# A change to a kernel

A Trainium2 kernel in raw Bass. Each change is traced through the code before it is run; then its result is given, and at the end why.

## The inputs

From the reference program:

~~~python
D_MODEL = 1024
BATCH = 1
SEQ = 256
DEPTH = 2
MEM_LEN = 256
GROUP_WIDTH = D_MODEL // 2
D_MIX = 3 * GROUP_WIDTH
MOBA_HEAD_DIM = 64
MOBA_HEADS = GROUP_WIDTH // MOBA_HEAD_DIM
MOBA_BLOCK = 256
MOBA_TOPK = 3
MOBA_Q_CHUNK = 16
HGRN_HEAD_DIM = 128
HGRN_HEADS = GROUP_WIDTH // HGRN_HEAD_DIM
HGRN_CHUNK = 64
MEM_HEAD_DIM = 128
MEM_HEADS = GROUP_WIDTH // MEM_HEAD_DIM
ROPE_THETA = 500000.0
ROPE_DIM = MOBA_HEAD_DIM // 4
NORM_EPS = 1e-6
IN_COLS = 3 * GROUP_WIDTH + 3 * GROUP_WIDTH + GROUP_WIDTH + D_MIX
CHUNK = 64
RMS_EPS = 1e-6
DN_HEADS = 4
DN_DK = 128
DN_DV = 128
DN_CONV = 4
DN_QKV = 2 * DN_HEADS * DN_DK + DN_HEADS * DN_DV
DN_VAL = DN_HEADS * DN_DV
RET_HEADS = 4
RET_DK = 128
RET_DV = 128
RET_QK = RET_HEADS * RET_DK
RET_VAL = RET_HEADS * RET_DV
ROPE_BASE = 10000.0
GN_EPS = 1e-5
POOL_WINDOWS = (2, 4, 8, 16)
POOL_GROUPS = 4
POOL_GROUP = 128
POOL_WIDTH = POOL_GROUPS * POOL_GROUP
N_BRANCH = 3
D_FF = -(-8 * D_MODEL // (3 * 256)) * 256
def setup_inputs(seed=0):
    out = dict(first_inputs(seed))
    for name, value in second_inputs(seed + 1).items():
        if name != "x":
            out[name + "_2"] = value
    return out
def setup_inputs(seed=0):
    import zlib
    import numpy as np
    out = dict(_drawn_inputs(seed))
    spreads = {}
    factors = {'moba_q_norm': 8.0,
     'moba_k_norm': 8.0,
     'hgrn_o_norm': 3.495,
     'mem_norm_g': 8.0,
     'mem_q_norm': 8.0,
     'mem_k_norm': 8.0,
     'hgrn_lb_logits': 3.122,
     'dn_out_norm_2': 3.759,
     'ret_out_norm_2': 3.28}
    for name, (base, spread) in spreads.items():
        noise = np.random.default_rng([zlib.crc32(name.encode()), seed]).standard_normal(out[name].shape)
        drawn = base * np.exp(spread * noise) if base else spread * noise
        out[name] = __import__('jax').numpy.asarray(drawn.astype(out[name].dtype))
    for name, factor in factors.items():
        out[name] = (out[name] * factor).astype(out[name].dtype)
    return out
~~~

## The kernel

This version passes the check below. Parts that the changes do not touch are left out, as marked.

~~~python
import numpy as np
import concourse.bass as bass
from concourse import mybir
from contextlib import ExitStack
P = 128
S = 256
TT = S // P
D = 1024
KD = D // P
DEPTH = 2
G = D // 2
MEM = 256
# ... lines 13 to 20 left out
SLOTS = 4
# ... lines 22 to 113 left out
GROUPS_2 = [("RQ", KD), ("RK", KD), ("Q", KD), ("K", KD), ("V", KD), ("RV", KD), ("PU", KD), ("RG", KD), ("DZ", KD)] \
    + [(f"G{j}", KD) for j in (2, 3, 4, 5, 0)] + [(f"BP{j}", NH) for j in range(2)] + [(f"BR{j}", NH) for j in range(2)] \
    + [("G1", KD)] + [(f"BD{j}", NH) for j in range(2)] \
    + [("M0", KD), ("M1", KD)] + [(f"F{j}", KD) for j in range(FF_G)] + [("E0", KF), ("E1", KF)]
GROUPS = [(f"A{l}.{g}", k) for l in range(DEPTH) for g, k in GROUPS_1] + [(f"B{l}.{g}", k) for l in range(DEPTH) for g, k in GROUPS_2]
GROUP_NO = {g: n for n, (g, _) in enumerate(GROUPS)}
# ... lines 120 to 123 left out
COL_2.update({f"G{j}": 4616 + 512 * j for j in range(6)})
BA_COL = 2048
def weight_units():
    out = []
    for g, (_, k) in enumerate(GROUPS):
# ... lines 129 to 135 left out
UNITS = weight_units()
SPLIT_MIX = {f"B{l}.{g}" for l in range(DEPTH) for g in COL_2}
SPLIT_A = {f"A{l}.{g}" for l in range(DEPTH) for g, _ in GROUPS_1}
BRANCHES = {f"B{l}.B{b}{j}" for l in range(DEPTH) for b in "PRD" for j in range(2)}
RING_MIX = SPLIT_MIX | BRANCHES
SPLIT = SPLIT_A | RING_MIX | {f"B{l}.{g}" for l in range(DEPTH) for g in ["M0", "M1"] + [f"F{j}" for j in range(FF_G)] + ["E0", "E1"]}
MIX_HI = 2
MIX_UNITS = {l: [u for u, (g, _, _) in enumerate(UNITS) if GROUPS[g][0] in RING_MIX and GROUPS[g][0][1] == str(l)] for l in range(DEPTH)}
AHEAD = 2
PART_K = 2
PARTS = [(u, k, min(PART_K, nk - k)) for u, (g, _, nk) in enumerate(UNITS) if GROUPS[g][0] in SPLIT for k in range(0, nk, PART_K)]
def halves_until(u):
    return sum(-(-nk // PART_K) for _, _, nk in UNITS[:u + 1])
def parts_until(u):
    return sum(1 for v, _, _ in PARTS if v <= u)
# ... lines 151 to 154 left out
def last_unit(group):
    return max(u for u, (g, _, _) in enumerate(UNITS) if g == GROUP_NO[group])
def first_unit(group):
    return min(u for u, (g, _, _) in enumerate(UNITS) if g == GROUP_NO[group])
def mixer_program(nc, w, out):
    F = mybir.dt.float32
# ... lines 161 to 165 left out
    with ctx:
        def sb(name, shape, dt=F):
            return ctx.enter_context(nc.sbuf_tensor(name, shape, dt))
        def sem(name):
            return ctx.enter_context(nc.semaphore(name))
        wt = sb("wt", [P, SLOTS, UNIT_K, F32_COLS])
        wt_byte = nc.sbuf_base - 4 * SLOTS * UNIT_K * F32_COLS
# ... lines 173 to 175 left out
        x = sb("x", [P, TT, D])
# ... lines 177 to 204 left out
        def region(at, *shape):
            n = int(np.prod(shape))
            assert at + n <= ARENA
            v = arena[:, at:at + n]
            if len(shape) == 1:
                return v
            names = "abcd"[:len(shape)]
            return v.rearrange(f"p ({' '.join(names)}) -> p {' '.join(names)}",
                               **{c: s for c, s in zip(names[:-1], shape[:-1])})
        R1 = {g: 1024 * n for n, g in enumerate(["QH", "FH", "IH", "QA", "KA", "VA", "QM", "Z0", "Z1", "Z2", "KM", "VM"])}
# ... lines 215 to 222 left out
        a_QT, a_KT, a_S, a_PT, a_o, a_hi = take(2048), take(1024), take(3072), take(3072), take(1024), take(2048)
        assert at <= ARENA, at
        mem_hat = region(a_memh, TT, KD, P)
        mem_s = region(a_memT, TT, KD, P)
        dtmp, etmp = region(a_memT, NH, S), region(a_memT + 1024, NH, S)
        qs, ks, cum = region(a_qs, NH, S), region(a_ks, NH, S), region(a_B, NH, S)
        qmul = [region(a_qm + 512 * i, NH, P) for i in range(2)]
        kmul = [region(a_km + 512 * i, NH, P) for i in range(2)]
        ks_back = region(a_km + 1024, NH, P)
        flips, both_st = region(a_lo, 2 * P), region(a_lo + 2 * P, NH, P)
# ... lines 233 to 238 stand in the diff
        xs = region(a_S, TT, D)
        sq = region(R1["KA"], 2048)
        o_tmp = region(a_o, TT, G)
        km_sq, qm_sq, z_sig = region(R1["Z0"], 8, P), region(a_S, 8, P), region(R1["KM"], TT, G)
        qk_sq = region(R1["Z0"], 2048)
        names_2 = ["Q", "K", "V", "DZ", "RQ", "RK", "RV", "RG", "PU", "G0", "G1", "G2", "G3", "G4", "G5"]
# ... lines 245 to 267 left out
        g_mp, g_fp = region(b_e + 2048, D), region(b_gf, D)
        pw = region(b_pw, 4, P)
        late_turns = region(b_turn, 4 * P)
        def turn(n):
            v = early_turns[:, (n - 1) * P:n * P] if n < 3 else late_turns[:, (n - 3) * P:(n - 2) * P]
            return v[:, None, :].to_broadcast([P, NH, P])
        xs2 = region(b_e, TT, D)
# ... lines 275 to 279 left out
        wt_rest = nc.alloc_sbuf_tensor_at("wt_rest", [P, SLOTS, UNIT_K, F32_COLS], FR, offset=wt_byte)
        wt_hi = [part(f"wt_hi{i}", [b_x + 2048, b_c + 1024, b_ml, b_kt][i], UNIT_K, F32_COLS) for i in range(SLOTS)]
# ... lines 282 to 288 left out
        mem_hi, mem_rest = part("mem_hi", a_PT, TT, KD, P), part("mem_rest", a_memT, TT, KD, P)
# ... lines 290 to 297 left out
        mres = region(R2["Q"], TT, D)
# ... lines 299 to 301 left out
        sum_hi = [part(f"sum_hi{j}", R2[f"G{4 + j}"], TT, 4, P) for j in range(2)]
        sum_rest = [part(f"sum_rest{j}", R2[f"G{2 + j}"], TT, 4, P) for j in range(2)]
        def reg(blk, g):
            return region((R1 if blk == "A" else R2)[g], TT, F32_COLS)
        def heads(v, n=NH):
            return v.rearrange("p t (h d) -> p (t h) d", h=n)
        gp = ctx.enter_context(nc.psum_tensor("gp", [P, 4, F32_COLS], F))
# ... lines 309 to 314 stand in the diff
        step_read = [sem(f"step_read{i}") for i in range(4)]
        pow_asked, pow_given = sem("pow_asked"), sem("pow_given")
        v_chain, a_chain = sem("v_chain"), sem("a_chain")
        out_done = sem("out_done")
        w_rounded, w_split = sem("w_rounded"), sem("w_split")
        named = {}
        pow_widths = []
        def sig(name):
            if name not in named:
                named[name] = sem(name)
            return named[name]
        def computed(step):
            return step_done, STEP_NO[step] + 1
        def read_out(step):
            return step_read[STEP_NO[step] % 4], STEP_NO[step] // 4 + 1
        def bank(step, *dims):
            v = mp[:, STEP_NO[step] % 4]
            if len(dims) == 2:
                n = dims[0] * dims[1]
                return v[:, 0:n].rearrange("p (a b) -> p a b", a=dims[0])
            return v[:, 0:dims[0]] if dims else v
        def group_bank(group, t):
            return gp[:, 2 * (GROUP_NO[group] % 2) + t]
        def summed(group):
            return w_used, halves_until(last_unit(group))
        def part_used(u, k):
            return w_used, halves_until(u - 1) + k // PART_K + 1
        def taken(group):
            return group_read[GROUP_NO[group] % 2], GROUP_NO[group] // 2 + 1
        def mixer_index(u):
            name = GROUPS[UNITS[u][0]][0]
            return MIX_UNITS[int(name[1])].index(u) if name in RING_MIX else None
        def first_index(u):
            return u - first_unit(f"A{GROUPS[UNITS[u][0]][0][1]}.KM")
        def rounded_part(u):
            if u == last_unit(f"A{DEPTH - 1}.O1"):
                return final_hi
            if GROUPS[UNITS[u][0]][0] in SPLIT_A:
                return out_hi[u % 2] if first_index(u) in (24, 25, 28, 29) else first_hi[u % 2]
            i = mixer_index(u)
            if i is None:
                return wt_hi[u % SLOTS]
            return wt_hi[i] if MIX_HI <= i < 2 * MIX_HI else mix_hi[i % MIX_HI]
        def rows_of(group, k, t):
            n = group[3:]
            if group in SPLIT_A and n in ("KM", "VM"):
                return mem_hi[:, t, k, :], mem_rest[:, t, k, :]
# ... lines 362 to 375 left out
            if n[0] == "F":
# ... lines 377 to 382 left out
        def group_banks(group):
            b = 2 * (GROUP_NO[group] % 2)
            return gp[:, b:b + 2, :]
# ... lines 386 to 389 left out
        def col(name, l):
            r0, k = COL_A[name]
            return cols[:, r0 + l * k:r0 + (l + 1) * k]
        def next_units(name):
            return [first_unit(name) + i for i in range(SLOTS)]
# ... lines 395 to 397 left out
        def unit_loads(u):
            g, k0, nk = UNITS[u]
            name = GROUPS[g][0]
            l, n = int(name[1]), name[3:]
            def piece(src, c0, width=F32_COLS, to=0):
                return (wt[:, u % SLOTS, 0:nk, to:to + width],
                        src[l, k0 * P:(k0 + nk) * P, c0:c0 + width].rearrange("(k p) n -> p k n", p=P))
            if name[0] == "A":
                if n in ("KM", "VM"):
                    return [piece(w["w_mem_kv"], 0 if n == "KM" else G)]
                if n[0] == "O":
                    return [piece(w["w_out"], G * int(n[1]))]
                return [piece(w["w_in"], COL_1[n])]
            if n in COL_2:
                return [piece(w["w_in_2"], COL_2[n])]
            j = int(n[-1]) if n[0] != "F" else int(n[1:])
            if n[0] == "B":
                return [piece(w[{"P": "w_branch_pool_2", "R": "w_branch_ret_2", "D": "w_branch_dn_2"}[n[1]]], G * j)]
            if n[0] == "M":
                return [piece(w["w_out_2"], G * j)]
            if n[0] == "F":
                return [piece(w["ffn_gate_2"], 256 * j, 256), piece(w["ffn_up_2"], 256 * j, 256, 256)]
            return [piece(w["ffn_down_2"], G * j)]
        slot_total = [0] * SLOTS
        unit_value = []
        for u in range(len(UNITS)):
            slot_total[u % SLOTS] += 16 * len(unit_loads(u))
            unit_value.append(slot_total[u % SLOTS])
# ... lines 426 to 434 stand in the diff
                                      ("lb", "hgrn_lb_logits"), ("pool_scale", "pool_scale_2")):
                        r0, k = COL_A[name]
                        sp.dma_start(small[r0:r0 + DEPTH * k, 0:P], w[src].rearrange("l (k p) -> (l k) p", p=P)).then_inc(loaded["rows"], 16)
                    sp.dma_start(small[0:TAP_ROWS, P:2 * P], w["dn_conv_2"].rearrange("l w (k p) -> (l w k) p", p=P)).then_inc(loaded["rows_b"], 16)
                    for name, src in (("ret_g", "ret_out_norm_2"), ("do_g", "dn_out_norm_2"), ("mq_g", "mem_q_norm"), ("mk_g", "mem_k_norm"),
                                      ("ho_g", "hgrn_o_norm")):
                        r0, k = COL_B[name]
                        sp.dma_start(small[r0:r0 + DEPTH * k, P:2 * P], w[src].rearrange("l (k p) -> (l k) p", p=P)).then_inc(loaded["rows_b"], 16)
                if u == SLOTS:
                    for c0, c1 in ((P, CONST_AT["cos"][0]), (CONST_AT["ret_decay"][0], CONST_AT["inv_freq"][0])):
                        sp.dma_start(const[:, c0:c1], w["shape_constants"][:, c0:c1]).then_inc(loaded["const"], 16)
                    c0 = LATER_AT["lower"][0]
                    sp.dma_start(flips, w["shape_constants"][:, c0:c0 + 2 * P]).then_inc(loaded["flips"], 16)
                    sp.dma_start(pos[:, :], w["positions"][0].rearrange("(t p) -> p t", p=P), allow_slow_non_contiguous=True).then_inc(loaded["gain1"], 16)
                    sp.dma_start(C("inv_freq"), w["shape_constants"][:, CONST_AT["inv_freq"][0]:CONST_COLS]).then_inc(loaded["gain1"], 16)
                    for l in range(DEPTH):
                        for dst, src in ((g_qk[:, l, 0], "moba_q_norm"), (g_qk[:, l, 1], "moba_k_norm"), (a_log[:, l], "dn_A_log_2"),
                                         (dt_bias[:, l], "dn_dt_bias_2")):
                            sp.dma_start(dst, w[src][l:l + 1].to_broadcast([P, dst.shape[1]])).then_inc(loaded["gain1"], 16)
                        sp.dma_start(w_ba[:, l], w["w_in_2"][l, :, BA_COL:BA_COL + 8].rearrange("(k p) n -> p k n", p=P)).then_inc(loaded["ba"], 16)
                if u >= SLOTS:
                    sp.wait_ge(w_used, halves_until(u - SLOTS))
                if u == last_unit(f"A{DEPTH - 1}.O1") + SLOTS:
                    c0 = LATER_AT["lower"][0]
                    sp.dma_start(lower, w["shape_constants"][:, c0:c0 + P]).then_inc(loaded["lower"], 16)
                if u == last_unit(f"A{DEPTH - 1}.O1") + 2 * SLOTS + 1:
                    c0 = LATER_AT["turn"][0]
                    for dst, c1 in ((early_turns, c0), (late_turns, c0 + 2 * P)):
                        sp.dma_start(dst, w["shape_constants"][:, c1:c1 + dst.shape[1]]).then_inc(loaded["masks"], 16)
                if u == last_unit(f"A{DEPTH - 1}.O1") + 2 * SLOTS:
                    c0, c1 = CONST_AT["cos"][0], CONST_AT["ret_decay"][0]
                    sp.dma_start(const[:, c0:c1], w["shape_constants"][:, c0:c1]).then_inc(loaded["const2"], 16)
                for dst, src in unit_loads(u):
                    sp.dma_start(dst, src).then_inc(w_loaded[u % SLOTS], 16)
            for t in range(TT):
                sp.wait_ge(sig("x_tile"), 2 * (3 * DEPTH) - TT + t + 1)
                sp.dma_start(out[0, t * P:(t + 1) * P, :], x[:, t, :]).then_inc(out_done, 16)
            sp.wait_ge(out_done, 16 * TT)
        @block.tensor
        def _(pe):
# ... lines 475 to 490 left out
            def split_part(n, t_range, tile_ready=None):
                u, k1, nk = PARTS[n]
                g, k0, _ = UNITS[u]
                group = GROUPS[g][0]
                hi, rest = rounded_part(u), wt_rest[:, u % SLOTS]
# ... lines 496 to 506 left out
                else:
                    for t in t_range:
                        if tile_ready is not None:
                            pe.wait_ge(*tile_ready(t))
# ... lines 511 to 517 left out
            def split_units(group, count, halfway=None, tile_ready=None):
                for _ in range(count):
                    u = state["unit"]
                    g, k0, _ = UNITS[u]
                    assert GROUPS[g][0] == group
                    state["unit"] += 1
                    if k0 == k_ends(group)[0] and g >= 2:
                        pe.wait_ge(group_read[g % 2], g // 2)
                    for n in range(parts_until(u - 1), parts_until(u)):
                        if halfway is not None and n > parts_until(u - 1):
                            halfway()
                        split_part(n, range(TT), tile_ready).then_inc(w_used, 1)
            def split_tail(count, between={}, signal=True, banks_of=None):
                first = state["unit"]
                state["unit"] += count
                for t in range(TT):
                    for u in range(first, first + count):
                        g, k0, _ = UNITS[u]
# ... lines 536 to 559 left out
            def rows_first(prefix, n):
                tile_taken(prefix, 0)
                def banks_of(g):
                    if n == DEPTH:
                        return sig("x_tile"), 2 * (n - 1) + 1
                    return sig("tile0_read"), 2 * (n - DEPTH - 1) + 1 + g - GROUP_NO[GROUPS[UNITS[state["unit"] - SLOTS][0]][0]]
                split_tail(SLOTS, {(0, 3): lambda: tile_transposes(prefix, n, 1), (1, 0): lambda: tile_taken(prefix, 1)}, signal=False, banks_of=banks_of)
            def x_transposes(names, src, n):
                for i in range(4):
# ... lines 569 to 581 stand in the diff
                begin("colB", (loaded["rows_b"], 16 * (1 + len(COL_B))))
# ... lines 583 to 593 stand in the diff
                split_units(s("FH"), 2)
                for t in range(TT):
                    transposes(s(f"kmT{t}"), [reg("A", "KM")[:, t, P * j:P * j + P] for j in range(4)], (sig("km_normed"), l + 1))
                for g in ("QH", "IH"):
                    split_units(s(g), 2)
                def hg_quad(step, keys, queries):
                    for h in range(NH):
# ... lines 601 to 610 left out
                def flip_values():
                    begin(s("ihr"), (loaded["flips"], 16))
# ... lines 613 to 619 left out
                km3 = reg("A", "KM").rearrange("p t (h m) -> p t h m", h=NH)
# ... lines 621 to 682 left out
                for src, n in (("QA", "qaT"), ("KA", "kaT")):
                    for t in range(TT):
                        transposes(s(f"{n}{t}"), [reg("A", src)[:, t, P * j:P * j + P] for j in range(4)], (sig("qk_rotated"), l + 1))
# ... lines 686 to 712 left out
            for l in range(DEPTH):
# ... lines 714 to 802 left out
                def pool_mix():
                    for i in range(2):
                        begin(s(f"py{i}"), read_out(s(f"pm{i}")), (loaded["early"], 16 * (l + 1)))
# ... lines 806 to 860 left out
                def sum_transposes(j):
                    for t in range(TT):
                        transposes(s(f"yT{2 * j + t}"), [reg("B", f"G{2 + j}")[:, t, P * q:P * q + P] for q in range(4)],
# ... lines 864 to 872 left out
                split_tail(SLOTS, {(0, 1): lambda: sum_transposes(1), (0, 2): lambda: sums_taken(1),
                                   (1, 2, "halfway"): lambda: tile_transposes(s("fT"), DEPTH + 2 * l + 1, 0)})
                rows_first(s("fT"), DEPTH + 2 * l + 1)
                def hid_transposes(j):
                    transposes(s(f"fh{j}"), [sg[:, j % 2, t, P * c:P * c + P] for c in range(2) for t in range(TT)], group_in(f"F{j}"))
# ... lines 878 to 881 left out
                for j in range(3, FF_G):
                    split_units(s(f"F{j}"), 1)
                    hid_transposes(j - 1)
                    split_units(s(f"F{j}"), 1)
# ... lines 886 to 891 left out
                split_units(s("E1"), -(-KF // UNIT_K) - SLOTS)
                split_tail(SLOTS, {(1, 2, "halfway"): lambda: tile_transposes(f"B{l + 1}.xT", DEPTH + 2 * l + 2, 0)} if l + 1 < DEPTH else {})
            assert state["unit"] == len(UNITS) and state["step"] == len(STEPS)
        @block.scalar
        def _(act):
# ... lines 897 to 901 left out
            def move(name, func=ACT.Copy, dst=None):
                act.wait_ge(*summed(name))
                dst = reg(name[0], name[3:]) if dst is None else dst
                nc.scalar.activation(dst, group_banks(name), func).then_inc(group_read[GROUP_NO[name] % 2], 1)
            def move_memory(name):
                act.wait_ge(*summed(name))
                for t in range(TT):
                    ins = nc.scalar.activation(reg("A", name[3:])[:, t], group_bank(name, t), ACT.Copy, scale=small[:, 504 + t:505 + t])
                ins.then_inc(group_read[GROUP_NO[name] % 2], 1)
            rounded = [0]
# ... lines 912 to 918 stand in the diff
                    elif GROUPS[UNITS[u][0]][0] in SPLIT_A:
                        n = first_index(u)
                        if n in (24, 25):
                            act.wait_ge(*computed(f"A{GROUPS[UNITS[u][0]][0][1]}.hg8"))
                        elif n > 25 or (u > n and n < 2):
                            act.wait_ge(*part_used(u - 4, k))
                        elif u >= 2:
                            act.wait_ge(*part_used(u - 2, k))
                    elif i is not None and i >= MIX_HI:
                        mixer = MIX_UNITS[int(GROUPS[UNITS[u][0]][0][1])]
                        if i < 2 * MIX_HI:
                            act.wait_ge(w_used, halves_until(mixer[0] - 1))
                        else:
                            act.wait_ge(*part_used(mixer[i - 2 * MIX_HI if i < 3 * MIX_HI else i - MIX_HI], k))
                    nc.scalar.activation(rounded_part(u)[:, k:k + nk, :], wt[:, u % SLOTS, k:k + nk, :], ACT.Copy)\
                        .then_inc(w_rounded, 1)
                    rounded[0] += 1
            def x_square(n, t, junk):
                if n > 0:
                    act.wait_ge(sig("x_tile"), 2 * (n - 1) + t + 1)
# ... lines 939 to 947 stand in the diff
            for t in range(TT):
                ins = nc.scalar.activation(region(R1["Z0"], TT, D)[:, t], region(a_S, TT, D)[:, t], ACT.Square, accum_out=small[:, 364 + t:365 + t])
            ins.then_inc(sig("mem_squared"), 1)
            for l in range(DEPTH):
                s = lambda n: f"A{l}.{n}"
                def round_until(i):
                    round_weights(parts_until(first_unit(s("KM")) + i))
                def evacuate(step, dst, src, scale=1.0):
                    act.wait_ge(*computed(s(step)))
                    nc.scalar.activation(dst, src, ACT.Copy, scale=scale).then_inc(step_read[STEP_NO[s(step)] % 4], 1)
                def y_rounded(j):
                    for t in range(TT):
                        act.wait_ge(*computed(s(f"yT{2 * j + t}")))
                        scale = 1.0 if j != 1 else col_b("ho_g", l)
                        nc.scalar.activation(gated_hi[j][:, t], bank(s(f"yT{2 * j + t}"), 4, P), ACT.Copy, scale=scale).then_inc(sig("y_rounded"), 1)
                def gate_sigmoid(j):
                    act.wait_ge(*taken(s(f"Z{j}")))
                    if j == 2:
                        act.wait_ge(*computed(s("ms3")))
# ... lines 967 to 992 left out
                                                       bias=small[:, 400 + 4 * t + h:401 + 4 * t + h],
                                                       accum_out=small[:, 408 + 4 * t + h:409 + 4 * t + h])
                        ins.then_inc(step_read[STEP_NO[s(f"ms{h}")] % 4], 1)
                if l == 0:
                    act.wait_ge(loaded["x"], 16)
                for t in range(TT):
# ... lines 999 to 1005 stand in the diff
                round_until(2)
                round_until(3)
                for t in range(TT):
                    act.wait_ge(*read_out(s(f"xT{2 * t}")))
                    act.wait_ge(*read_out(s(f"xT{2 * t + 1}")))
                    nc.scalar.activation(first_hT_hi[:, t], hT[:, t], ACT.Copy).then_inc(sig("first_rounded"), 1)
                act.wait_ge(sig("mem_rstd"), 1)
                move_memory(s("KM"))
                act.wait_ge(*taken(s("KM")))
                nc.scalar.activation(km_sq, heads(reg("A", "KM")), ACT.Square).then_inc(sig("km_squared"), 1)
# ... lines 1016 to 1024 left out
                move(s("FH"), dst=cum.rearrange("p (b c) s -> p b (c s)", b=2))
                round_until(7)
                round_weights(parts_until(first_unit(s("KM")) + 8) - 1)
# ... lines 1028 to 1032 left out
                for t in range(TT):
                    evacuate(f"kmT{t}", reg("A", "KM")[:, t, :], bank(s(f"kmT{t}")), small[:, 508 + l:509 + l])
# ... lines 1035 to 1069 left out
                for t in range(TT):
                    st = s(f"qaT{t}")
                    act.wait_ge(*computed(st))
# ... lines 1073 to 1078 left out
                for t in range(TT):
                    act.wait_ge(*computed(s(f"hgo{t}")))
                    nc.scalar.activation(region(a_B, TT, G)[:, t], bank(s(f"hgo{t}")), ACT.Square).then_inc(sig("ho_squared"), 1)
# ... lines 1082 to 1095 left out
                if l + 1 < DEPTH:
                    act.wait_ge(*computed(s("oa1")))
                    for t in range(TT):
                        act.wait_ge(sig("mem_gained"), 4 + t + 1)
                        nc.scalar.activation(mem_hi[:, t], mem_s[:, t], ACT.Copy).then_inc(sig("mem_rounded"), 1)
# ... lines 1101 to 1107 left out
            def h_round(prefix, gain, t, dst):
                for i in (2 * t, 2 * t + 1):
                    st = f"{prefix}{i}"
                    act.wait_ge(*computed(st))
                    for k in range(4):
                        ins = nc.scalar.activation(dst[:, t, 4 * (i % 2) + k, :], bank(st, 4, P)[:, k, :], ACT.Copy,
                                                   scale=gain[:, 4 * (i % 2) + k:4 * (i % 2) + k + 1])
                    ins.then_inc(sig("h_rounded"), 1)
            for l in range(DEPTH):
                s = lambda n: f"B{l}.{n}"
                def next_rows(t, n, upcoming, rows_out):
                    if t == 1 and upcoming:
                        round_weights(parts_until(upcoming[2]) - 1)
# ... lines 1121 to 1151 left out
                def evacuate(step, dst, src, scale=1.0):
                    act.wait_ge(*computed(s(step)))
                    nc.scalar.activation(dst, src, ACT.Copy, scale=scale).then_inc(step_read[STEP_NO[s(step)] % 4], 1)
# ... lines 1155 to 1183 left out
                act.dma_start(pw, w["pool_w_2"][l].rearrange("g c d -> c g d")).then_inc(loaded["early"], 16)
                act.dma_start(g_fp, w["ffn_post_norm_2"][l:l + 1].to_broadcast([P, D])).then_inc(loaded["late"], 16)
                round_until(13)
                for j, g in enumerate("QKV"):
                    for t in range(TT):
                        st = s(f"bT{j}{t}")
                        act.wait_ge(*computed(st))
# ... lines 1191 to 1202 left out
                for n, g in enumerate(("DZ", "G2", "G3", "G4", "G5", "G0", None)):
# ... lines 1204 to 1207 left out
                    if g is not None:
                        move(s(g), ACT.Sigmoid if g[0] == "G" else ACT.Copy)
                    if n == 0:
                        act.wait_ge(*taken(s("RG")))
                        nc.scalar.activation(region(b_x, TT, G), reg("B", "RG"), ACT.Sigmoid).then_inc(sig("out_sig"), 1)
                        act.wait_ge(*taken(s("DZ")))
                        nc.scalar.activation(region(b_x + 1024, TT, G), reg("B", "DZ"), ACT.Sigmoid).then_inc(sig("out_sig"), 1)
# ... lines 1215 to 1223 left out
                    if n == 4:
                        for i in range(2):
                            act.wait_ge(*computed(s(f"py{i}")))
                            for q in range(2):
                                ins = nc.scalar.activation(po_hi[:, 2 * i + q, :], bank(s(f"py{i}"), 2, S)[:, q, :], ACT.Copy,
                                                           scale=col("pool_scale", l)[:, 2 * i + q:2 * i + q + 1])
                            ins.then_inc(sig("po_rounded"), 1)
                def round_retention(t):
                    act.wait_ge(*computed(s(f"oT_r{t}")))
# ... lines 1233 to 1236 left out
                act.dma_start(g_mp, w["mix_post_norm_2"][l:l + 1].to_broadcast([P, D])).then_inc(loaded["late"], 16)
# ... lines 1238 to 1246 left out
                for t in range(TT):
                    act.wait_ge(*computed(s(f"oT_d{t}")))
# ... lines 1249 to 1251 left out
                def round_sum(j):
                    for t in range(TT):
                        act.wait_ge(*computed(s(f"yT{2 * j + t}")))
# ... lines 1255 to 1259 left out
                result((s("M0"), s("M1")), DEPTH + 2 * l, next_units(s("F0")),
                       lambda t: h_round(s("fT"), col("ffn_pre", l), t, hT_hi))
                def turned(j):
                    act.wait_ge(*computed(s(f"fh{j}")))
                    nc.scalar.activation(hid_hi[:, j], bank(s(f"fh{j}"), 2, S), ACT.Copy).then_inc(sig("turned"), 1)
                for j in range(FF_G):
                    round_weights(parts_until(last_unit(s(f"F{j}")) + AHEAD))
                    if j > 1:
                        turned(j - 2)
                    act.wait_ge(*summed(s(f"F{j}")))
                    gate = group_banks(s(f"F{j}"))[:, :, 0:S]
# ... lines 1271 to 1273 left out
                round_weights(parts_until(last_unit(s("E1"))))
                if l + 1 < DEPTH:
                    result((s("E0"), s("E1")), DEPTH + 2 * l + 1, next_units(f"B{l + 1}.RQ"),
                           lambda t: h_round(f"B{l + 1}.xT", col("mix_pre", l + 1), t, mix_hT_hi))
# ... lines 1278 to 1280 left out
        def _(dve):
# ... lines 1282 to 1289 left out
            def mul(o, i0, i1):
                return nc.vector.tensor_tensor(o, i0, i1, ALU.mult)
            def add(o, i0, i1):
                return nc.vector.tensor_tensor(o, i0, i1, ALU.add)
            def sub(o, i0, i1):
                return nc.vector.tensor_tensor(o, i0, i1, ALU.subtract)
            def ask(src, n, scale, eps, at=0):
                pow_widths.append((at, n))
                nc.vector.tensor_scalar(rs_in[:, at:at + n], src, scale, eps, ALU.mult, ALU.add).then_inc(pow_asked, 1)
                return len(pow_widths), at, n
            def given(asked):
                count, at, n = asked
                dve.wait_ge(pow_given, count)
                return rs_out[:, at:at + n]
            def rstd(src, n, scale, eps):
                return given(ask(src, n, scale, eps))
            halved = [0]
            def weight_rests(count):
                while halved[0] < count:
                    u, k, nk = PARTS[halved[0]]
                    dve.wait_ge(w_rounded, halved[0] + 1)
                    sub(wt_rest[:, u % SLOTS, k:k + nk, :], wt[:, u % SLOTS, k:k + nk, :], rounded_part(u)[:, k:k + nk, :].bitcast(F))\
                        .then_inc(w_split, 1)
                    halved[0] += 1
            def over(v2, n, d):
                return v2[:, :, None].to_broadcast([P, n, d])
            def head_norm(vw, n, d, gain, scale, eps, tmp2):
                v(mul(tmp2, vw, vw))
                v(nc.vector.tensor_reduce(small[:, 420:420 + n], tmp2, X, ALU.add))
                r = rstd(small[:, 420:420 + n], n, scale, eps)
                v(mul(vw, vw, over(r, n, d)))
                if gain is not None:
                    v(mul(vw, vw, gain))
            def absolute(o, i):
# ... lines 1324 to 1344 stand in the diff
            copy(small[:, 504:506], r).then_inc(sig("mem_rstd"), 1)
            def rotation_angles():
                dve.wait_ge(loaded["ident"], 16)
                dve.wait_ge(loaded["gain1"], 16 * (2 + 4 * DEPTH))
                pf, ang, turns = small[:, 288:290], small[:, 304:320].rearrange("p (t j) -> p t j", t=2), small[:, 352:360]
                an = small[:, 304:320]
                red, co, tr = small[:, 320:336], small[:, 336:352], small[:, 440:456]
                v(nc.vector.tensor_scalar(pf, pos[:, :], 1.0, None, ALU.mult))
                v(mul(ang, pf[:, :, None].to_broadcast([P, 2, ROT]), C("inv_freq")[:, None, :].to_broadcast([P, 2, ROT])))
# ... lines 1354 to 1361 left out
            def zeros():
                dve.wait_ge(sig("rot_ready"), 1)
                v(copy(rot[:, :, 2:4, :], rot[:, :, 0:2, :]))
                dve.wait_ge(loaded["const"], 16 * 2)
                dve.wait_ge(loaded["ba"], 16 * DEPTH)
                v(copy(w_ba_parts[:, :, :, 0:8], w_ba[:, :, :, :]))
                sub(w_ba_parts[:, :, :, 8:16], w_ba[:, :, :, :], w_ba_parts[:, :, :, 0:8].bitcast(F)).then_inc(sig("ba_split"), 1)
            def normed_T(step, src_gain, dst):
                dve.wait_ge(*computed(step))
                evac(mul(dst, bank(step, 4, P), src_gain[:, :, None].to_broadcast([P, 4, P])), step)
            def norm_tile(n, t, dst, meanwhile=None):
                dve.wait_ge(sig("x_sq"), 2 * n + t + 1)
                asked = ask(small[:, 360 + t:361 + t], 1, 1.0 / D, 1e-6)
# ... lines 1375 to 1377 left out
                nc.vector.tensor_scalar(dst[:, t], x[:, t], r[:, 0:1], None, ALU.mult).then_inc(sig("x_normed"), 1)
            rows_split = [0]
            def h_rest(prefix, gain, t, hi, rest):
                for i in (2 * t, 2 * t + 1):
# ... lines 1382 to 1384 left out
                    for k in range(4):
                        c = 4 * (i % 2) + k
                        ins = nc.vector.scalar_tensor_tensor(rest[:, t, c, :], bank(st, 4, P)[:, k, :], gain[:, c:c + 1],
                                                             hi[:, t, c, :].bitcast(F), ALU.mult, ALU.subtract)
                    evac(ins, st)
            def next_rows(t, n, upcoming, rows_out):
                if t == 1 and upcoming:
                    weight_rests(parts_until(upcoming[2]) - 1)
                if n < 3 * DEPTH:
                    norm_tile(n, t, xs2, (lambda: weight_rests(parts_until(upcoming[2]))) if t == 1 and upcoming else None)
                if upcoming and t == 0:
                    rows_out(t)
                    weight_rests(parts_until(upcoming[0]))
                elif upcoming:
                    weight_rests(parts_until(upcoming[3]))
                    rows_out(t)
            def scale_memory(l):
                for t in range(TT):
                    mul(mem_s[:, t], mem_hat[:, t], col("mem_norm_g", l)[:, :, None].to_broadcast([P, KD, P])).then_inc(sig("mem_gained"), 1)
            def memory_rests():
                for t in range(TT):
                    dve.wait_ge(sig("mem_rounded"), 4 + t + 1)
                    sub(mem_rest[:, t], mem_s[:, t], mem_hi[:, t].bitcast(F)).then_inc(sig("mem_scaled"), TT)
            for l in range(DEPTH):
                s = lambda n: f"A{l}.{n}"
                def rests_until(i):
                    weight_rests(parts_until(first_unit(s("KM")) + i))
# ... lines 1412 to 1414 left out
                if l == 0:
                    for t in range(TT):
                        norm_tile(0, t, xs)
                    dve.wait_ge(*computed("colA"))
                    evac(copy(cols[:, 16:COL_A_ROWS], bank("colA", COL_A_ROWS)[:, 16:COL_A_ROWS]), "colA")
                    dve.wait_ge(*computed("colB"))
# ... lines 1421 to 1426 left out
                for i in range(4):
                    t, q = divmod(i, 2)
                    normed_T(s(f"xT{i}"), col("norm_g", l)[:, 4 * q:4 * q + 4], hT[:, t, 4 * q:4 * q + 4, :])
                for t in range(TT):
                    dve.wait_ge(sig("first_rounded"), TT * l + t + 1)
                    sub(first_hT_rest[:, t], hT[:, t], first_hT_hi[:, t].bitcast(F)).then_inc(sig("first_split"), 1)
                rests_until(3)
                dve.wait_ge(sig("km_squared"), l + 1)
                km = heads(reg("A", "KM"))
# ... lines 1436 to 1446 left out
                if l == 0:
                    zeros()
                    dd, e = small[:, 480:488], small[:, 488:496]
                    v(sub(dd[:, 0:4], col("lb", 1), col("lb", 0)))
                    v(sub(dd[:, 4:8], col("lb", 0), col("lb", 1)))
# ... lines 1452 to 1455 left out
                weight_rests(parts_until(first_unit(s("KM")) + 8) - 1)
                dve.wait_ge(sig("hg_ln"), l + 1)
                v(nc.vector.scalar_tensor_tensor(etmp, cum, 0.0, dtmp, ALU.min, ALU.subtract))
                if l > 0:
                    v(add(etmp, etmp, lbs[:, 4:8][:, :, None].to_broadcast([P, NH, S])))
# ... lines 1461 to 1477 left out
                def diff(n):
                    m = 2 ** (n - 1)
                    ends = cum.rearrange("p h (c i) -> p h c i", i=64)[:, :, :, 63:64].rearrange("p h c o -> p h (c o)")
                    if n <= 6:
                        b = cum.rearrange("p h (b m) -> p (h b) m", m=2 * m)
                        dv = dtmp.rearrange("p h (b m) -> p (h b) m", m=2 * m)
                        sub(dv, b, b[:, :, m - 1:m].to_broadcast([P, 1024 // (2 * m), 2 * m])).then_inc(sig("hg_diff"), 1)
                    else:
                        c4 = cum.rearrange("p h (c i) -> p (h c) i", i=64)
                        d4 = dtmp.rearrange("p h (c i) -> p (h c) i", i=64)
                        if n == 7:
                            v(copy(d4[:, 1::2, :], c4[:, 1::2, :]))
                            sub(d4[:, 0::2, :], c4[:, 0::2, :], c4[:, 0::2, 63:64].to_broadcast([P, 8, 64])).then_inc(sig("hg_diff"), 1)
                        else:
# ... lines 1492 to 1498 left out
                            sub(d5[:, :, 0, :], c5[:, :, 0, :], two.to_broadcast([P, NH, 64])).then_inc(sig("hg_diff"), 1)
# ... lines 1500 to 1517 left out
                def collect(n):
                    st = s(f"hg{n}")
                    dve.wait_ge(*computed(st))
# ... lines 1521 to 1526 left out
                def collect_tile(t):
                    dst = hst[:, 0] if t == 0 else hst[:, 1, :, ::-1]
                    v(nc.vector.copy_predicated(dst, over_heads(upper if t == 0 else first_lower), both_st))
                    st = s(f"hg0_{t}")
                    dve.wait_ge(*computed(st))
                    evac(nc.vector.copy_predicated(dst, over_heads(ident), bank(st, NH, P)), st)
                def attn_scores(h0):
                    for h in range(h0, h0 + 4):
                        dve.wait_ge(*computed(s(f"sc{h}")))
# ... lines 1536 to 1562 left out
                if l == 0:
                    dve.wait_ge(loaded["flips"], 16)
# ... lines 1565 to 1590 left out
                for h in range(NH):
                    dve.wait_ge(*computed(s(f"ms{h}")))
# ... lines 1593 to 1611 left out
                for t in range(TT):
                    st = s(f"om{t}")
                    dve.wait_ge(*computed(st))
# ... lines 1615 to 1639 left out
                for t in range(TT):
                    st = s(f"oa{t}")
                    dve.wait_ge(*computed(st))
# ... lines 1643 to 1677 left out
            for l in range(DEPTH):
# ... lines 1679 to 1682 left out
                def add_result(names, gain, n, upcoming=(), rows_out=None):
# ... lines 1684 to 1688 left out
                    def squared(count):
                        dve.wait_ge(sig("res_sq"), 4 * border + count)
# ... lines 1691 to 1727 left out
                def silu(j):
                    dve.wait_ge(sig("conv_sig"), 3 * l + j + 1)
                    src, sg3, dst = (z[:, 4 * j:4 * j + 4, :] for z in (cT3, e3, conv))
# ... lines 1731 to 1735 left out
                dve.wait_ge(*computed(s("ba")))
# ... lines 1737 to 1739 left out
                dve.wait_ge(*computed(s("bat")))
# ... lines 1741 to 1752 left out
                copy(gbc, gates[:, :, None].to_broadcast([P, 8, P])).then_inc(sig("gates_ready"), 1)
# ... lines 1754 to 1756 left out
                dve.wait_ge(*computed(s("cg")))
                v(copy(small[:, 56:64], bank(s("cg"))[:, 0:8]))
                evac(sub(small[:, 64:72], bank(s("cg"))[:, 8:16], small[:, 56:64]), s("cg"))
                dve.wait_ge(*computed(s("gb0")))
                evac(sub(decay[:, 0], bank(s("gb0"), NH, P), over(small[:, 56:60], NH, P)), s("gb0"))
                dve.wait_ge(*computed(s("gb1")))
# ... lines 1763 to 1801 left out
                dve.wait_ge(loaded["masks"], 16 * 2)
# ... lines 1803 to 1806 left out
                for t, dst in enumerate((both_m, late_m)):
                    dve.wait_ge(*computed(s(f"mm{t}")))
# ... lines 1809 to 1811 left out
                for t in range(TT):
                    dve.wait_ge(*computed(s(f"at{t}")))
# ... lines 1814 to 1818 left out
                dve.wait_ge(*computed(s("mi")))
# ... lines 1820 to 1823 left out
                for n in range(len(LEVELS)):
                    if n > 1:
                        st = s(f"T{n}")
                        dve.wait_ge(*computed(st))
                        evac(mul(left_inv, bank(st, NH, P), turn(n)), st)
                    rests_until(17 + 2 * n)
                    if n > 0:
                        st = s(f"Z{n}")
                        dve.wait_ge(*computed(st))
# ... lines 1833 to 1836 left out
                        else:
                            for t in range(TT):
                                mul(invT[:, t], both_inv, upper_lower[:, t][:, None, :].to_broadcast([P, NH, P])).then_inc(sig("inverse"), 1)
                    if n < 6:
                        rests_until(18 + 2 * n)
                    if n == 0:
                        dve.wait_ge(loaded["const2"], 16)
# ... lines 1844 to 1860 left out
                    if n == 2:
                        for i, dst in enumerate((rst[:, 0], rst[:, 1], rst_late[:, :, :])):
                            dve.wait_ge(*computed(s(f"rs{i}")))
# ... lines 1864 to 1884 left out
                def gate_pool(j):
                    n = s(f"BP{j}")
                    dve.wait_ge(*summed(n))
                    dve.wait_ge(*group_in(f"G{2 + j}"))
                    gt = reg("B", f"G{2 + j}")
                    mul(gt, gt, group_banks(n)).then_inc(group_read[GROUP_NO[n] % 2], 1)
                def add_branch(b, g0, j):
                    n = s(f"{b}{j}")
                    dve.wait_ge(*group_in(f"G{g0 + j}"))
# ... lines 1894 to 1943 left out
                dve.wait_ge(loaded["late"], 16 * 2 * (l + 1))
# ... lines 1945 to 1968 left out
        def _(pool):
# ... lines 1970 to 1994 left out
~~~

## The check

Each version is built for the chip and then run in the instruction-level simulator with its race detector on. The run must end, and the outputs must be finite and agree with the reference within bounds. A version can fail by a data race, a semaphore race, a deadlock, NaN or inf, wrong values, a read of memory that it has not written, or a refusal by the build. The simulator fills memory that was never written with NaN and refuses most reads of bytes that still belong to an earlier tile. The race detector takes semaphore waits and drains, with what follows from them, as order. Queue order serves between TensorE's matmuls and transposes, except in the row-tile case below; on another engine it does not order a compute instruction's write after an earlier compute instruction's read, whatever the distance. It also counts as data races, when nothing orders them, two engines on one PSUM bank and 32-partition quadrant, reads included; two matmuls from different row tiles of one tiling mode into one bank and quadrant; and two Pool instructions in which different Q7 cores both read or both write the same 16 partitions, the cores being counted from each operand's start partition. A wait on an engine's compute instruction covers its earlier compute instructions. Most reads of SBUF or PSUM bytes last written under another tensor's name are refused, padding included.

## Change 1, to the kernel above

~~~diff
--- before.py
+++ after.py
@@ -233,6 +233,7 @@
         first_lower, flip = flips[:, 0:P], flips[:, P:2 * P]
         hst, hst_off = region(a_st, TT, NH, P), region(a_sto, NH, P)
         restart = region(a_rm, 1024)
+        idle_tile = region(a_o, P)
         QT, KT = region(a_QT, NH_A, S), region(a_KT, 4, S)
         sco, prT = region(a_S, NH_A, 384), region(a_PT, NH_A, 384)
         msc, mprT = region(a_S, NH, TT, MEM), region(a_PT, NH, 4, P)
@@ -309,6 +310,7 @@
         mp = ctx.enter_context(nc.psum_tensor("mp", [P, 4, F32_COLS], F))
         loaded = {n: sem("loaded_" + n) for n in ("ident", "const", "const2", "gain0", "rows", "rows_b", "x", "mem0", "mem1", "gain1", "early", "late", "ba", "flips", "lower", "masks")}
         w_loaded = [sem(f"w_loaded{i}") for i in range(SLOTS)]
+        first_part = sem("first_part")
         w_used = sem("w_used")
         group_read = [sem(f"group_read{i}") for i in range(2)]
         step_done = sem("step_done")
@@ -426,9 +428,13 @@
         @block.sync
         def _(sp):
             sp.dma_start(const[:, 0:P], w["shape_constants"][:, 0:P]).then_inc(loaded["ident"], 16)
-            for t in range(TT):
-                sp.dma_start(region(a_S, TT, D)[:, t], w["mem"][0, t * P:(t + 1) * P, :]).then_inc(loaded[f"mem{t}"], 16)
-            for u in range(len(UNITS)):
+            for q in range(2):
+                sp.dma_start(region(a_S, TT, D)[:, :, G * q:G * q + G], w["mem"][0][:, G * q:G * q + G].rearrange("(t p) d -> p t d", p=P))\
+                    .then_inc(loaded[f"mem{q}"], 16)
+                (dst, src), = unit_loads(0)
+                sp.dma_start(dst[:, PART_K * q:PART_K * q + PART_K], src[:, PART_K * q:PART_K * q + PART_K])\
+                    .then_inc(first_part if q == 0 else w_loaded[0], 16)
+            for u in range(1, len(UNITS)):
                 if u == 2:
                     sp.dma_start(x[:, :, :], w["x"][0].rearrange("(t p) d -> p t d", p=P)).then_inc(loaded["x"], 16)
                     for name, src in (("norm_g", "norm_g"), ("mix_pre", "mix_pre_norm_2"), ("ffn_pre", "ffn_pre_norm_2"),
@@ -569,13 +575,19 @@
                     t, q = divmod(i, 2)
                     transposes(names(i), [src[:, t, (4 * q + j) * P:(4 * q + j + 1) * P] for j in range(4)],
                                (sig("x_normed"), 2 * n + t + 1))
+            def keep_clock(count):
+                for _ in range(count):
+                    nc.tensor.matmul(gp[:, 3, 0:P], idle_tile, idle_tile, start=True, stop=True)
+            pe.wait_ge(sig("idle_tile"), 1)
+            keep_clock(4)
             pe.wait_ge(loaded["ident"], 16)
             begin("colM", (loaded["gain0"], 16))
             end(nc.tensor.transpose(bank("colM")[:, 0:16], small[0:16, 0:P], ident[0:16, 0:16]))
+            keep_clock(4)
             for i in range(4):
-                t, q = divmod(i, 2)
+                q, t = divmod(i, 2)
                 transposes(f"memT{i}", [region(a_S, TT, D)[:, t, (4 * q + j) * P:(4 * q + j + 1) * P] for j in range(4)],
-                           (loaded[f"mem{t}"], 16))
+                           (loaded[f"mem{q}"], 16))
             def columns():
                 begin("colA", (loaded["rows"], 16 * 5))
                 end(nc.tensor.transpose(bank("colA")[:, 0:COL_A_ROWS], small[0:COL_A_ROWS, 0:P], ident[0:COL_A_ROWS, 0:COL_A_ROWS]))
@@ -583,11 +595,11 @@
                 end(nc.tensor.transpose(bank("colB")[:, 0:COL_B_ROWS], small[0:COL_B_ROWS, P:2 * P], ident[0:COL_B_ROWS, 0:COL_B_ROWS]))
             for l in range(DEPTH):
                 s = lambda n: f"A{l}.{n}"
-                split_units(s("KM"), 1, tile_ready=lambda t: (sig("mem_scaled"), 4 * l + TT * (t + 1)))
+                split_units(s("KM"), 1, tile_ready=lambda t: (sig("mem_scaled"), t + 1 if l == 0 else 4 * l + TT * (t + 1)))
                 if l == 0:
                     columns()
                     pe.wait_ge(sig("cleared"), 1)
-                split_units(s("KM"), 1)
+                split_units(s("KM"), 1, tile_ready=lambda t: (sig("mem_scaled"), 4 * l + TT + t + 1 if l == 0 else 4 * l + 4))
                 x_transposes(lambda i: s(f"xT{i}"), xs, l)
                 split_units(s("VM"), 2)
                 pe.wait_ge(sig("first_split"), TT * (l + 1))
@@ -912,7 +924,7 @@
             def round_weights(count):
                 while rounded[0] < count:
                     u, k, nk = PARTS[rounded[0]]
-                    act.wait_ge(w_loaded[u % SLOTS], unit_value[u])
+                    act.wait_ge(*((first_part, 16) if u == 0 and k == 0 else (w_loaded[u % SLOTS], unit_value[u])))
                     i = mixer_index(u)
                     if u == last_unit(f"A{DEPTH - 1}.O1"):
                         act.wait_ge(*summed(f"A{DEPTH - 1}.Z0"))
@@ -939,9 +951,11 @@
                 nc.scalar.activation(junk, x[:, t, :], ACT.Square, accum_out=small[:, 360 + t:361 + t]).then_inc(sig("x_sq"), 1)
             act.dma_start(small[0:16, 0:P], w["mem_norm_g"].rearrange("l (k p) -> (l k) p", p=P)).then_inc(loaded["gain0"], 16)
             for i in range(4):
-                t, q = divmod(i, 2)
+                q, t = divmod(i, 2)
+                if i == 2:
+                    round_weights(2)
                 act.wait_ge(sig("mem_gained"), i + 1)
-                if i == 3:
+                if i == 1:
                     round_weights(1)
                 nc.scalar.activation(mem_hi[:, t, 4 * q:4 * q + 4, :], mem_s[:, t, 4 * q:4 * q + 4, :], ACT.Copy).then_inc(sig("mem_rounded"), 1)
             round_weights(parts_until(1))
@@ -999,7 +1013,7 @@
                     x_square(l, t, sq[:, t * D:(t + 1) * D])
                 if l == 0:
                     for i in range(4):
-                        t, q = divmod(i, 2)
+                        q, t = divmod(i, 2)
                         nc.scalar.activation(mem_hat[:, t, 4 * q:4 * q + 4, :], bank(f"memT{i}", 4, P), ACT.Copy)\
                             .then_inc(step_read[STEP_NO[f"memT{i}"] % 4], 1)
                     act.wait_ge(sig("cleared"), 1)
@@ -1324,21 +1338,21 @@
                 return nc.vector.scalar_tensor_tensor(o, i, -1.0, i, ALU.mult, ALU.max)
             def copy(o, i):
                 return nc.vector.tensor_copy(o, i)
+            nc.vector.memset(idle_tile, 0.0).then_inc(sig("idle_tile"), 1)
             v(nc.vector.memset(minus_half[:, :], -0.5))
             dve.wait_ge(*computed("colM"))
             evac(copy(cols[:, 0:16], bank("colM", 16)), "colM")
-            for i in range(4):
-                t, q = divmod(i, 2)
-                dve.wait_ge(*computed(f"memT{i}"))
-                mul(mem_s[:, t, 4 * q:4 * q + 4, :], bank(f"memT{i}", 4, P),
-                    col("mem_norm_g", 0)[:, 4 * q:4 * q + 4][:, :, None].to_broadcast([P, 4, P])).then_inc(sig("mem_gained"), 1)
-            for i in range(4):
-                t, q = divmod(i, 2)
-                if i == 2:
-                    weight_rests(1)
-                dve.wait_ge(sig("mem_rounded"), i + 1)
-                sub(mem_rest[:, t, 4 * q:4 * q + 4, :], mem_s[:, t, 4 * q:4 * q + 4, :], mem_hi[:, t, 4 * q:4 * q + 4, :].bitcast(F))\
-                    .then_inc(sig("mem_scaled"), 1)
+            for q in range(2):
+                for t in range(TT):
+                    dve.wait_ge(*computed(f"memT{TT * q + t}"))
+                    mul(mem_s[:, t, 4 * q:4 * q + 4, :], bank(f"memT{TT * q + t}", 4, P),
+                        col("mem_norm_g", 0)[:, 4 * q:4 * q + 4][:, :, None].to_broadcast([P, 4, P])).then_inc(sig("mem_gained"), 1)
+                for t in range(TT):
+                    dve.wait_ge(sig("mem_rounded"), TT * q + t + 1)
+                    sub(mem_rest[:, t, 4 * q:4 * q + 4, :], mem_s[:, t, 4 * q:4 * q + 4, :], mem_hi[:, t, 4 * q:4 * q + 4, :].bitcast(F))\
+                        .then_inc(sig("mem_scaled"), 1)
+                    if q == 0:
+                        weight_rests(t + 1)
             weight_rests(parts_until(1))
             dve.wait_ge(sig("mem_squared"), 1)
             r = rstd(small[:, 364:366], 2, 1.0 / D, 1e-6)
~~~

### Trace

1. Hunks in order.
 - `idle_tile = region(a_o, P)`: 128 fp32 columns of the arena.
 - `first_part`: new semaphore.
 - Sync: `mem` loads by column halves on `mem0`/`mem1`; unit 0 loads as two halves on `first_part` and `w_loaded[0]`; loop starts at 1.
 - TensorE: `keep_clock` matmuls into `gp[:, 3, 0:P]`; `memT` order becomes `q, t`; `tile_ready` counts on `mem_scaled`.
 - ScalarE: the wait for part 0, the order of `mem_hi`, `round_weights(1)` and `(2)`, and the order of `mem_hat`.
 - VectorE: `idle_tile` memset and a merged `mem_s`/`mem_rest`/`weight_rests` loop.

2. Who writes `idle_tile`, and under which name? `nc.vector.memset(idle_tile, 0.0).then_inc(sig("idle_tile"), 1)` writes it through `region`, so under the arena's name, and both matmul operands read it under that name. `pe.wait_ge(sig("idle_tile"), 1)` precedes the first `keep_clock(4)`, and only one increment exists. The operands are fp32 in SBUF, [128,128] each, and the output is fp32 in PSUM, 512 bytes inside one 2 KiB bank; all are legal for TensorE. The tile fits, since `o_tmp = region(a_o, TT, G)` takes 1024 columns at the same offset. Zero times zero stays finite.

3. Can a later writer of `a_o` overtake the idle reads? The second batch is issued before `memT0`. A wait on `memT0` covers earlier TensorE instructions. VectorE waits for `memT0` before its first `mem_s` write, and ScalarE waits on `mem_gained` after that, so subsequent work on both engines is ordered after the idle reads. The `a_o` reader/writer shown, `o_tmp`, belongs to the mixer's output. The Pool block and the `first_hi` address are left out; a Pool write there cannot be tested on the printed lines.

4. Does the idle output disturb bank 3 of `gp`? `group_bank` gives `gp[:, 2*(GROUP_NO % 2) + t]`, so group 0 has banks 0 and 1, and group 1 has banks 2 and 3. `split_units` calls KM first, so bank 3 is next written by group 1, on the same engine. The Trainium skill's PSUM page says matmul writes land in issue order, and that a `first_mm` matmul clears the bits of the whole bank over its quadrants. The idle matmuls span all 128 rows, so no pair of row tiles arises with a full-height group. The `start` flag of the group matmul is in left-out lines, but the first use of a bank must already be safe against arbitrary bits. The bank is read only after `summed(group)`. That closes the collision question.

5. Weight unit 0. KM is split in two units of KD = 8, so 4 k each. `PARTS` begins (0,0,2), (0,2,2), (1,0,2), (1,2,2). The sync loop writes `dst[:, 0:2]` with `first_part` 16, then `dst[:, 2:4]` with `w_loaded[0]` 16. `unit_value[0]` is still 16, since `unit_loads(0)` has one piece. ScalarE part 0 waits for `first_part` 16; part 1 waits for `w_loaded[0]` 16. Could 16 come from another transfer? Unit 4 shares slot 0, but waits for `w_used` at `halves_until(0)` = 2, which follows the use of both halves. Its value is 32, equal to `unit_value[4]`. Each semaphore has one DMA in flight, as the skill's DMA page asks. `wt_rest` of part 0 lies over `wt[:, 0, 0:2]`, which is disjoint from the half that may still be landing.

6. Memory halves. `mem{q}` now means columns 512q to 512q+511 of both tiles.

 | step | q | t | source blocks | wait |
 |---|---|---|---|---|
 | memT0 | 0 | 0 | 0–3 | mem0 |
 | memT1 | 0 | 1 | 0–3 | mem0 |
 | memT2 | 1 | 0 | 4–7 | mem1 |
 | memT3 | 1 | 1 | 4–7 | mem1 |

 VectorE reads `memT{TT*q + t}` into `mem_s[:, t, 4q:4q+4]`; ScalarE's `mem_hat` uses the same mapping. All four places agree. The full-row `ACT.Square` needs both halves loaded: ScalarE has waited for `mem_gained` 4, hence `memT3`, hence `mem1`, and `memT0` for `mem0`.

7. Is there a cycle between VectorE and ScalarE?
 - VectorE does two `mem_s` writes: `mem_gained` 1, 2.
 - ScalarE i=0 waits 1, gives `mem_rounded` 1; i=1 waits 2, runs `round_weights(1)` giving `w_rounded` 1, then `mem_rounded` 2.
 - VectorE t=0 waits `mem_rounded` 1, gives `mem_scaled` 1, then `weight_rests(1)` waits `w_rounded` 1.
 - VectorE t=1 waits `mem_rounded` 2, gives `mem_scaled` 2, then `weight_rests(2)` waits `w_rounded` 2.
 - ScalarE i=2 runs `round_weights(2)` before waiting for `mem_gained` 3, so that arrives.
 - VectorE q=1 gives `mem_gained` 3, 4; ScalarE gives `mem_rounded` 3, 4; `mem_scaled` ends at 4.
 The placement of `round_weights(2)` before the wait on 3 breaks the cycle.

8. In-place rests: `mem_rest` and `mem_s` share `a_memT`. Does the q=0 rest destroy bytes q=1 needs? The q=0 rest covers k 0–3 and the q=1 write covers k 4–7 of each tile, disjoint. Each rest waits for ScalarE's read of those same elements through `mem_rounded` TT*q+t+1. The read of `mem_s` by `sub` follows its write through `mem_gained` then `mem_rounded`. Names match: no `mem_s` block is read after its `mem_rest` is written in this stretch.

9. TensorE counts, layer 0: the first KM unit holds k 0–3 and waits t+1 = 1, 2; those are exactly the q=0 rests. The second holds k 4–7 and waits 3, 4, exactly the q=1 rests. `mem_hi` is covered because each rest waited for its rounding. Layer 1: unit 0 waits 6, 8; `memory_rests` adds TT = 2 per tile to 4, giving 6, 8. The second unit waits 8, already reached. VectorE is the only shown incrementer, and the counts are monotone.

10. PSUM banks of the steps. Taking `colM` as step 0, `memT3` reuses its bank, and `colM` is evacuated before any `mem_s` multiply. ScalarE's later `mem_hat` read follows `mem_gained` 4, so it does not meet VectorE's reads of those banks. `columns()` needs those banks released; ScalarE reaches the release through `round_weights(parts_until(1))` for units 0 and 1, with no `w_used` wait there since `u >= 2` fails. The 581 region's `columns` and `cleared` waits are unmoved.

11. Weighing: no printed place leaves a read early, a count unreachable or a bank shared. The riskiest new access is TensorE's reading of k 4–7 on counts 3 and 4; `tile_ready` for the second unit closes it. The left-out Pool lines and `first_hi` address leave a small doubt about `a_o`. The forecast is a pass.

Verdict before the run: it passes the check (chance of passing: 86 in 100).

### Result

The version passed the check. It also gave the right result on a Trainium2 chip.

## Why change 1 passed

A near version deadlocked:

~~~text
DeadlockException: Deadlock detected!
simulate(): machine quiescent with 29 timeline(s) still parked — deadlock:
  core 0 I-10590: parked on SemWait { wait: SyncWait { sync_type: semaphore, id: 134, ant_name: Some("w_rounded"), wait_mode: sem_ge_imm, wait_value: Some(2), wait_reg: None }, receive_overhead_ns: 7 }
  core 0 I-126: parked on SemWait { wait: SyncWait { sync_type: semaphore, id: 121, ant_name: Some("w_used"), wait_mode: sem_ge_imm, wait_value: Some(2), wait_reg: None }, receive_overhead_ns: 0 }
[cut]
~~~

From that version to this one:

~~~diff
--- before.py
+++ after.py
@@ -953,9 +953,9 @@
             for i in range(4):
                 q, t = divmod(i, 2)
+                if i == 2:
+                    round_weights(2)
                 act.wait_ge(sig("mem_gained"), i + 1)
                 if i == 1:
                     round_weights(1)
-                if i == 2:
-                    round_weights(2)
                 nc.scalar.activation(mem_hi[:, t, 4 * q:4 * q + 4, :], mem_s[:, t, 4 * q:4 * q + 4, :], ACT.Copy).then_inc(sig("mem_rounded"), 1)
             round_weights(parts_until(1))
~~~

The version holds because ScalarE runs `round_weights(2)` at `i == 2` before `act.wait_ge(sig("mem_gained"), i + 1)`, which then asks for 3. VectorE now finishes column half 0 before it starts half 1. At q=0, t=1 it calls `weight_rests(2)`, which waits for `w_rounded` 2, and only after that does it issue the multiply that raises `mem_gained` to 3. The second rounding must therefore not stand behind that 3. In the printed order its own wait is `w_loaded[0]` 16, which depends on neither engine, and the `mem_gained` waits before it ask only for 1 and 2, which VectorE gives before it waits for `w_rounded`.

The near version has the same two ScalarE lines in the other order. ScalarE waits for `mem_gained` 3 before giving the second `w_rounded`, while VectorE waits for `w_rounded` 2 before giving the third `mem_gained`. The message shows I-10590 parked on `w_rounded` at 2, likely VectorE's `weight_rests(2)`. I-126, parked on `w_used` at 2, is likely the sync queue waiting to reload slot 0 with `halves_until(0)`; that is a consequence. ScalarE's own wait is not among the lines shown. The rule comes from the code: each queue runs its waits in program order, and here each engine's increment stands behind its wait.

The trace in hindsight. The forecast was right. Step 7 decided it: it runs both engines through every count and names the placement of `round_weights(2)` before the wait on 3 as what breaks the cycle, which is the line the near version moves. Step 4 rested on the left-out order of `GROUPS_1`, step 5 on the left-out `UNIT_K` (the message's `w_used` value of 2 agrees with two halves), and step 10 on the left-out step list. The doubt in steps 3 and 11 about left-out Pool lines and the `first_hi` address over `a_o` is settled for the simulator by its pass; on the chip the result was right.

To carry over. When a change interleaves two loops on one engine that were separate before, list the waits and increments of that engine and its partner in program order, and check that no increment either needs stands behind a wait that the other can only meet afterwards.
